# A change to a kernel

A Trainium2 kernel in raw Bass. Each change is traced through the code before it is run; then its result is given, and at the end why.

## The inputs

From the reference program:

~~~python
D_MODEL = 1024
BATCH = 1
SEQ = 1024
DEPTH = 1
CHUNK = 64
MIX_WIDTH = D_MODEL
CONV_WIDTH = MIX_WIDTH // 2
CONV_KERNEL = 31
HGRN_WIDTH = MIX_WIDTH - CONV_WIDTH
HGRN_HEAD_DIM = 128
HGRN_HEADS = HGRN_WIDTH // HGRN_HEAD_DIM
IN_WIDTH = 2 * CONV_WIDTH + 4 * HGRN_WIDTH
D_FF = -(-8 * D_MODEL // (3 * 256)) * 256
N_MOD = 6
EPS = 1e-6
kernel_name = "hymba_conformer_hgrn2_adaln_block"
_drawn_inputs = setup_inputs
def setup_inputs(seed: int = 0) -> dict:
    key = jax.random.key(seed)
    ks = jax.random.split(key, 20)
    nrm = lambda k, shape, s: jax.random.normal(k, shape, jnp.float32) * s
    gain = lambda k, shape: 1.0 + nrm(k, shape, 0.05)
    return {
        "x": nrm(ks[0], (BATCH, SEQ, D_MODEL), 1.0),
        "c": nrm(ks[1], (BATCH, D_MODEL), 1.0),
        "w_ada": nrm(ks[2], (DEPTH, D_MODEL, N_MOD * D_MODEL), D_MODEL ** -0.5),
        "b_ada": nrm(ks[3], (DEPTH, N_MOD * D_MODEL), 0.02),
        "g_pre_mix": gain(ks[4], (DEPTH, D_MODEL)),
        "g_post_mix": gain(ks[5], (DEPTH, D_MODEL)),
        "w_in": nrm(ks[6], (DEPTH, D_MODEL, IN_WIDTH), D_MODEL ** -0.5),
        "conv_w": nrm(ks[7], (DEPTH, CONV_KERNEL, CONV_WIDTH), CONV_KERNEL ** -0.5),
        "conv_b": nrm(ks[8], (DEPTH, CONV_WIDTH), 0.02),
        "conv_ln_g": gain(ks[9], (DEPTH, CONV_WIDTH)),
        "conv_ln_b": nrm(ks[10], (DEPTH, CONV_WIDTH), 0.02),
        "hgrn_lower_bounds": nrm(ks[11], (DEPTH, HGRN_WIDTH), 0.1),
        "hgrn_norm_g": gain(ks[12], (DEPTH, HGRN_HEAD_DIM)),
        "w_out": nrm(ks[13], (DEPTH, MIX_WIDTH, D_MODEL), MIX_WIDTH ** -0.5),
        "g_pre_ffn": gain(ks[14], (DEPTH, D_MODEL)),
        "g_post_ffn": gain(ks[15], (DEPTH, D_MODEL)),
        "w_ffn_in": nrm(ks[16], (DEPTH, D_MODEL, 2 * D_FF), D_MODEL ** -0.5),
        "w_ffn_out": nrm(ks[17], (DEPTH, D_FF, D_MODEL), D_FF ** -0.5),
    }
def setup_inputs(seed=0):
    import zlib
    import numpy as np
    out = dict(_drawn_inputs(seed))
    spreads = {}
    factors = {'conv_b': 6.503, 'conv_ln_g': 2.985, 'conv_ln_b': 8.0, 'hgrn_norm_g': 3.073}
    for name, (base, spread) in spreads.items():
        noise = np.random.default_rng([zlib.crc32(name.encode()), seed]).standard_normal(out[name].shape)
        drawn = base * np.exp(spread * noise) if base else spread * noise
        out[name] = __import__('jax').numpy.asarray(drawn.astype(out[name].dtype))
    for name, factor in factors.items():
        out[name] = (out[name] * factor).astype(out[name].dtype)
    return out
~~~

## The kernel

This version passes the check below. Parts that the changes do not touch are left out, as marked.

~~~python
from contextlib import ExitStack
import concourse.bass as bass
from concourse import mybir
F32 = mybir.dt.float32
F32R = mybir.dt.float32r
BF16 = mybir.dt.bfloat16
I32 = mybir.dt.int32
ALU = mybir.AluOpType
ACT = mybir.ActivationFunctionType
AX_X = mybir.AxisListType.X
ds = bass.ds
P = 128
D = 1024
S = 1024
KT = D // P
TT = S // P
HALF = 512
CHUNK = 64
TAPS = 31
HEADS = 4
# ... lines 21 to 24 left out
EPS = 1e-6
LEVELS = [64, 32, 16, 8, 4, 2]
RAW = 2
WS = 3
N_IN = 6 * 4
N_OUT = KT
N_FFN = 3 * FFT
# ... lines 32 to 44 stand in the diff
class Tally:
    def __init__(self, eng, sem):
        self.eng, self.sem, self.base, self.turn, self.per, self.n = eng, sem, 0, 0, 0, 0
    def done(self, instruction):
        instruction.then_inc(self.sem, 1)
        self.n += 1
    def wait(self, behind=0):
        self.eng.wait_ge(self.sem, self.base + self.turn * self.per + self.n - behind)
    def last(self):
        return self.sem, self.base + self.turn * self.per + self.n
    def enter(self, turn, per):
        self.base, self.turn, self.per, self.n = self.base + self.n, turn, per, 0
    def leave(self, turns):
        assert self.n == self.per, (self.n, self.per)
        self.base, self.turn, self.per, self.n = self.base + self.per * turns, 0, 0, 0
def build(nc, t_in, out):
# ... lines 61 to 70 left out
    with ctx:
        def sem(name):
            return ctx.enter_context(nc.semaphore(name))
        def group(specs):
            made = []
            with ExitStack() as place:
                for name, shape, dt in specs:
                    made.append(place.enter_context(nc.sbuf_tensor(name, shape, dt)))
            return made
        def keep(name, shape, dt=F32):
            return ctx.enter_context(nc.sbuf_tensor(name, shape, dt))
        ident = keep("ident", [P, P])
        ones = keep("ones", [P, P])
        masks = keep("masks", [P, len(LEVELS), P])
# ... lines 85 to 87 left out
        vec = keep("vec", [P, ROWS])
# ... lines 89 to 98 left out
        ss = keep("ss", [P, 4, TT])
        rs = keep("rs", [P, 4, TT])
        ggb = keep("ggb", [P, D])
        raw = keep("raw", [P, RAW, D])
# ... lines 103 to 112 stand in the diff
        hb_lo = keep("hb_lo", [P, 4, S], F32R)
# ... lines 114 to 126 stand in the diff
        full1, = group([("full1", [P, 2, HALF], F32)])
        _, _, gate, ufull, u_hi, u_lo = group([
            ("yt_", [P, KT, S], F32), ("x1_", [P, TT, D], F32), ("gate", [P, S], F32),
            ("ufull", [P, S], F32), ("u_hi", [P, 2, S], F32R), ("u_lo", [P, 2, S], F32R)])
        _, _, tail_tmp = group([("yt__", [P, KT, S], F32), ("x1__", [P, TT, D], F32),
                                ("tail_tmp", [P, 2, D], F32)])
        pair = [ctx.enter_context(nc.psum_tensor(f"pair{i}", [P, S], F32)) for i in range(4)]
        def bank(i):
            return pair[i // 2][:, (i % 2) * HALF:(i % 2 + 1) * HALF]
# ... lines 136 to 156 left out
        gate_sig = sem("gate_sig")
        q_evac = sem("q_evac")
        og_evac = sem("og_evac")
        vt_evac = sem("vt_evac")
        z_evac = sem("z_evac")
        u_evac = sem("u_evac")
        ada_loaded = [sem(f"ada_loaded{i}") for i in range(2)]
        ada_used = sem("ada_used")
        modt_summed = sem("modt_summed")
        modt_ready = sem("modt_ready")
        z_log = sem("z_log")
        tap_done = sem("tap_done")
        y_stored = sem("y_stored")
        og_stored = sem("og_stored")
        v_turned = sem("v_turned")
        v_ready = sem("v_ready")
# ... lines 173 to 181 stand in the diff
        ln_dve = sem("ln_dve")
        ln_act = sem("ln_act")
        mt_ready = sem("mt_ready")
        ggb_pe = sem("ggb_pe")
# ... lines 186 to 191 left out
        ufull_ready = sem("ufull_ready")
        uhi_ready = sem("uhi_ready")
        u_ready = sem("u_ready")
        down_ready = sem("down_ready")
# ... lines 196 to 203 stand in the diff
                eng.wait_ge(s_, n)
            eng.sem_inc(passed, 1)
        block = ctx.enter_context(nc.Block())
        @block.sync
        def _(sp):
# ... lines 209 to 235 left out
            sp.wait_ge(og_stored, 16 * HEADS + 16 * CREDIT)
            sp.wait_ge(y_stored, 16 * CT + 16 * CREDIT)
            sp.wait_ge(v_ready, HEADS + CREDIT)
            for par in range(2):
# ... lines 240 to 248 stand in the diff
            for n in range(ahead, N_OUT):
                load(N_IN + n, w_out_d[:, :, n * P:(n + 1) * P], N_IN + n - 1)
            G0 = N_IN + N_OUT
            load(G0, w_up_d[:, :, 0:P], G0 - 1)
# ... lines 253 to 269 left out
        def _(pool):
# ... lines 271 to 289 left out
            def split(j, loads, free):
                apart(pool, (raw_loaded[j % RAW], loads), *([(w_used, free)] if free is not None else []))
                hi, lo, src = w_hi[:, j % WS, :], w_lo[:, j % WS, :], raw[:, j % RAW, :]
                me.done(pool.tensor_copy(hi, src))
                me.wait()
# ... lines 295 to 309 stand in the diff
            for s_ in (og_evac, vt_evac, v_ready):
                act.sem_inc(s_, CREDIT)
            for s_ in (og_stored, y_stored):
                act.sem_inc(s_, 16 * CREDIT)
            def root_mean_square(src, junk, col, which, count):
                me.done(act.activation(junk, src, ACT.Square, accum_out=ss[:, which, col:col + 1]))
                me.wait()
                return act.activation(rs[:, which, col:col + 1], ss[:, which, col:col + 1], ACT.Sqrt,
                                      scale=1.0 / count, bias=EPS)
            act.wait_ge(vec_ready, 2)
            act.activation(cond[:, :], vec[:, ROW_C:ROW_C + KT], ACT.Silu).then_inc(cond_ready, 1)
# ... lines 321 to 331 left out
            def hi_parts(call, full):
                for g in range(16):
# ... lines 334 to 336 left out
                    act.activation(dst, full[:, g % 2, :], ACT.Copy).then_inc(hi_ready, 1)
            hi_parts(0, full0)
            act.wait_ge(h_ready, 16)
            with act.Fori(0, 4) as t:
                me.enter(t, 3)
                for j in range(KT):
# ... lines 343 to 350 stand in the diff
                apart(act, me.last())
                me.done(act.activation(b[:, t, :], b[:, t, :], ACT.Exp, scale=-1.0))
                apart(act, me.last())
                act.activation(b[:, t, :], b[:, t, :], ACT.Ln, bias=1.0).then_inc(z_log, 1)
                apart(act, (w_used, t * 6 + 4))
                act.activation(q[:, t, :], pair[1][:, :], ACT.Silu).then_inc(q_evac, 1)
                act.wait_ge(w_used, t * 6 + 5)
                act.wait_ge(og_stored, t * 16 + 16 * CREDIT)
                act.activation(ogt[:, :], pair[0][:, :], ACT.Silu).then_inc(og_evac, 1)
                act.wait_ge(og_evac, t + 1 + CREDIT)
                act.dma_start(og_spill[:, t, :], ogt[:, :]).then_inc(og_stored, 16)
                act.wait_ge(w_used, t * 6 + 6)
                act.activation(vt[:, :], pair[1][:, :], ACT.Copy).then_inc(vt_evac, 1)
                apart(act, (v_turned, t + 1))
                act.activation(v[:, :, ds(t * P, P)], pair[2][:, :].rearrange("s (c n) -> s c n", n=P),
                               ACT.Copy).then_inc(v_ready, 1)
# ... lines 367 to 404 stand in the diff
                    act.wait_ge(ln_pe, 1 + t - 1)
                act.activation(ln_sq[:, t % 2, :], y4[:, t, :], ACT.Square).then_inc(ln_act, 1)
            act.wait_ge(ln_pe, 1 + CT)
            me.done(act.activation(ln_rs[:, :], pair[1][:, :], ACT.Ln, scale=1.0 / (CT * P), bias=EPS))
            me.wait()
            act.activation(ln_rs[:, :], ln_rs[:, :], ACT.Exp, scale=-0.5).then_inc(ln_act, 1)
            for t in range(CT):
                act.wait_ge(ln_dve, CT + t + 1 + max(0, t - 1))
                act.activation(ln_f[:, t % 2, :], y4[:, t, :], ACT.Silu, scale=vec[:, ROW_LNG + t:ROW_LNG + t + 1],
                               bias=vec[:, ROW_LNB + t:ROW_LNB + t + 1]).then_inc(ln_act, 1)
# ... lines 415 to 456 left out
            silu_gate(FFT - 1, 6 * (FB - 1) + F0 + 3)
            u_hi_part(FFT - 1, 1)
            for i in range(TT):
                tail_norm(1, i)
# ... lines 461 to 467 stand in the diff
            me.done(dve.memset(scan_keep[:, 0:S:CHUNK], 0.0))
            dve.wait_ge(vec_turned, 1)
            dve.tensor_copy(vec[:, :], pair[3][:, 0:ROWS]).then_inc(vec_ready, 1)
            me.done(dve.tensor_copy(conv_w_col[:, :], pair[3][:, P:P + TAPS * CT]))
            dve.wait_ge(vec_ready, 1)
            lbv = vec[:, ROW_LB:ROW_LB + HEADS]
            dve.tensor_tensor(lb_tmp[:, 0, :], lbv, lbv, ALU.subtract).then_inc(vec_ready, 1)
# ... lines 475 to 504 left out
            def modulate(call, full, shift):
                def lo(g):
                    kt, half = g // 2, g % 2
                    dve.wait_ge(hi_ready, 16 * call + g + 1)
                    cols = slice(half * HALF, (half + 1) * HALF)
# ... lines 510 to 527 left out
            with dve.Fori(0, 4) as t:
# ... lines 529 to 535 left out
                for j in range(KT):
# ... lines 537 to 539 left out
                    else:
                        dve.wait_ge(ada_used, t * KT + j + CREDIT)
                        i_ = dve.scalar_tensor_tensor(out=acc[:, :], in0=ada[:, j % 2, :], scalar=cond[:, j:j + 1],
                                                      in1=acc[:, :], op0=ALU.mult, op1=ALU.add)
                    i_.then_inc(ada_used, 1)
# ... lines 545 to 552 stand in the diff
                        for h in range(2):
                            dst = y[:, h * HALF:(h + 1) * HALF]
                            src = u[:, h * HALF + j:h * HALF + j + HALF]
                            if j == 0:
                                i_ = dve.tensor_scalar(dst, src, tile_w[:, 0:1], tile_cols[:, 0:1], ALU.mult, ALU.add)
                            else:
                                dve.wait_ge(tap_done, t * 2 * TAPS + (2 * j + h - 1) + CREDIT)
                                i_ = dve.scalar_tensor_tensor(out=dst, in0=src, scalar=tile_w[:, j:j + 1], in1=dst,
                                                              op0=ALU.mult, op1=ALU.add)
                            i_.then_inc(tap_done, 1)
# ... lines 563 to 576 left out
            dve.wait_ge(modt_ready, 4 + CREDIT)
            dve.scalar_tensor_tensor(out=gs[:, 1, :], in0=mod[:, 32:40], scalar=1.0,
                                     in1=vec[:, ROW_GPRE2:ROW_GPRE2 + KT], op0=ALU.add, op1=ALU.mult).then_inc(mod_ready, 1)
            dve.tensor_tensor(gg[:, 0, :], mod[:, 16:24], vec[:, ROW_GPOST1:ROW_GPOST1 + KT], ALU.mult).then_inc(mod_ready, 1)
            dve.tensor_tensor(gg[:, 1, :], mod[:, 40:48], vec[:, ROW_GPOST2:ROW_GPOST2 + KT], ALU.mult).then_inc(mod_ready, 1)
            me.wait()
            dve.wait_ge(w_used, N_IN)
            dve.wait_ge(v_ready, HEADS + CREDIT)
            dve.wait_ge(og_stored, 16 * HEADS + 16 * CREDIT)
# ... lines 586 to 677 stand in the diff
                                         op0=ALU.mult, op1=ALU.add).then_inc(ln_dve, 1)
            dve.wait_ge(ln_act, CT + 1)
            def ln_lo(t):
                dve.wait_ge(ln_act, CT + 1 + 2 * (t + 1))
                dve.tensor_tensor(ha_lo[:, t, :], ln_f[:, t % 2, :], ha_hi[:, t, :], ALU.subtract).then_inc(ln_dve, 1)
            for t in range(CT):
                dve.tensor_tensor(y4[:, t, :], y4[:, t, :], ln_rs[:, :], ALU.mult).then_inc(ln_dve, 1)
# ... lines 685 to 745 left out
        def _(pe):
# ... lines 747 to 768 left out
            def split_product(dst, slot, w_cols, x_hi, x_lo, first, last):
                wh, wl = w_hi[:, slot, w_cols], w_lo[:, slot, w_cols]
                steps = [(wh, x_hi), (wh, x_lo), (wl, x_hi)]
                for s_, (w, x) in enumerate(steps):
                    for half in range(2):
                        cols = slice(half * HALF, (half + 1) * HALF)
                        i_ = pe.matmul(dst[:, cols], w, x[:, cols], start=first and s_ == 0, stop=last and s_ == 2)
                return i_
            def project(dst, slot):
                for kt in range(KT):
                    hi, lo = (ha_hi, ha_lo) if kt < 4 else (hb_hi, hb_lo)
                    i_ = split_product(dst, slot, slice(kt * P, (kt + 1) * P), hi[:, kt % 4, :], lo[:, kt % 4, :],
                                       kt == 0, kt == KT - 1)
# ... lines 782 to 788 stand in the diff
                    project(pair[j % 2], j % WS).then_inc(w_used, 1)
                    if j == 2:
                        pe.wait_ge(ada_used, t * KT + KT + CREDIT)
                        pe.wait_ge(modt_ready, t + CREDIT)
                        column_sums(acc, pair[3][:, 288:288 + KT], KT).then_inc(modt_summed, 1)
                pe.wait_ge(vt_evac, t + 1 + CREDIT)
                pe.wait_ge(v_ready, t + CREDIT)
                for c in range(TT):
                    i_ = pe.transpose(pair[2][:, c * P:(c + 1) * P], vt[:, c * P:(c + 1) * P], ident[:, :])
# ... lines 798 to 845 stand in the diff
                    cols = slice(half * HALF, (half + 1) * HALF)
                    i_ = pe.matmul(pair[0][:, cols], ones[:, :], y4[:, t, cols], start=t == 0, stop=t == CT - 1)
            i_.then_inc(ln_pe, 1)
            for t in range(CT):
                pe.wait_ge(ln_act, t + 1)
                for half in range(2):
                    cols = slice(half * HALF, (half + 1) * HALF)
                    i_ = pe.matmul(pair[1][:, cols], ones[:, :], ln_sq[:, t % 2, cols], start=t == 0, stop=t == CT - 1)
                i_.then_inc(ln_pe, 1)
            def gg_rows(call):
                for n in range(KT):
                    i_ = pe.matmul(pair[3][:, n * P:(n + 1) * P], gg[:, call, n:n + 1].to_broadcast([P, P]), ident[:, :],
# ... lines 858 to 864 stand in the diff
                pe.wait_ge(w_split, need)
                if free is not None:
                    pe.wait_ge(mt_ready, free)
                project(pair[j], slot).then_inc(w_used, 1)
# ... lines 869 to 940 left out
~~~

## The check

Each version is built for the chip and then run in the instruction-level simulator with its race detector on. The run must end, and the outputs must be finite and agree with the reference within bounds. A version can fail by a data race, a semaphore race, a deadlock, NaN or inf, wrong values, a read of memory that it has not written, or a refusal by the build. The simulator fills memory that was never written with NaN and refuses most reads of bytes that still belong to an earlier tile. The race detector takes semaphore waits and drains, with what follows from them, as order. Queue order serves between TensorE's matmuls and transposes, except in the row-tile case below; on another engine it does not order a compute instruction's write after an earlier compute instruction's read, whatever the distance. It also counts as data races, when nothing orders them, two engines on one PSUM bank and 32-partition quadrant, reads included; two matmuls from different row tiles of one tiling mode into one bank and quadrant; and two Pool instructions in which different Q7 cores both read or both write the same 16 partitions, the cores being counted from each operand's start partition. A wait on an engine's compute instruction covers its earlier compute instructions. Most reads of SBUF or PSUM bytes last written under another tensor's name are refused, padding included.

## Change 1, to the kernel above

~~~diff
--- before.py
+++ after.py
@@ -32,13 +32,15 @@
 N_CHUNKS = N_IN + N_OUT + N_FFN
 ROW_C, ROW_GPRE1, ROW_GPOST1, ROW_GPRE2, ROW_GPOST2 = 0, 8, 16, 24, 32
 ROW_BADA, ROW_CB, ROW_LNG, ROW_LNB, ROW_LB, ROW_NG, ROWS = 40, 88, 92, 96, 100, 104, 105
-AT_DVE = ["DKD", "D0", "KD", "QE", "D1", "XL0", "X0", "D2", "XL1", "X1", "PD", "P0", "D3", "XL2", "X2", "P1",
-          "D4", "XL3", "X3", "P2", "D5", "XL4", "X4", "P3", "XL5", "X5", "P4", "ST1", "ST1", "ST1", "ST1", "P5",
-          "SS", "ST0", "ST0", "ST0", "ST0", "ON", "MIX", "LO"]
-AT_ACT = ["KC", "VC", "EKD", "EB", "EL0", "E0", "EL1", "E1", "EL2", "E2", "KDT", "EL3", "E3", "EL4", "E4",
-          "EL5", "E5", "SQ", "LN", "RSTD", "HI"]
-AT_PE = ["KDT", "DIAG", "S0", "S1", "S2", "S3", "S4", "S5", "C0", "C1", "O", "OT"]
-AT_DVE0 = 2
+POOL_F = ["DKD", "D0", "KD", "QE", "D1", "D2", "D3", "D4", "D5"]
+POOL_B = ["LO"]
+ACT_F = ["KC", "VC", "EKD", "EB", "EL0", "E0", "EL1", "E1", "KDT", "EL2", "E2", "EL3", "E3", "EL4", "E4", "EL5", "E5"]
+ACT_B = ["SQ", "LN", "RSTD", "HI"]
+DVE_F = ["XL0", "X0", "XL1", "X1", "PD", "P0", "XL2", "X2", "P1", "XL3", "X3", "P2", "XL4", "X4", "P3",
+         "XL5", "X5", "P4"] + ["ST1"] * 4 + ["ST0"] * 4 + ["P5"]
+DVE_B = ["SS", "ON", "MIX"]
+PE_F = ["KDT", "DIAG", "S0", "S1", "S2", "C0", "C1", "S3", "S4", "S5"]
+PE_B = ["O", "OT"]
 VEC_LOADS = 12
 CREDIT = 1
 LN_DVE = 3 * CT
@@ -103,10 +105,10 @@
         w_hi = keep("w_hi", [P, WS, D], F32R)
         w_lo = keep("w_lo", [P, WS, D], F32R)
         w2k = [P, HEADS, P]
-        xr, dd, ee, qe, kd, kc, kdt, vc, sq, on = group([
-            ("xr", [P, 3, HEADS, P], F32), ("dd", [P, 2, HEADS, P], F32), ("ee", [P, 2, HEADS, P], F32),
-            ("qe", w2k, F32), ("kd", w2k, F32), ("kc", w2k, F32), ("kdt", w2k, F32), ("vc", w2k, F32),
-            ("sq", w2k, F32), ("on", w2k, F32)])
+        xr, dd, ee, qe, kd, kc, kdt, vc = group([
+            ("xr", [P, 3, HEADS, P], F32), ("dd", [P, 3, HEADS, P], F32), ("ee", [P, 3, HEADS, P], F32),
+            ("qe", [P, 2, HEADS, P], F32), ("kd", w2k, F32), ("kc", w2k, F32), ("kdt", w2k, F32),
+            ("vc", [P, 2, HEADS, P], F32)])
         ha_hi = keep("ha_hi", [P, 4, S], F32R)
         ha_lo = keep("ha_lo", [P, 4, S], F32R)
         hb_hi = keep("hb_hi", [P, 4, S], F32R)
@@ -114,13 +116,14 @@
         x0, ada0, acc0, _, full0 = group([("x0", [P, TT, D], F32), ("ada0", [P, 3, 2 * D], F32),
                                           ("acc0", [P, 2 * D], F32), ("pad0", [P, 16], F32),
                                           ("full0", [P, 2, HALF], F32)])
-        q, k, b, v, u, y, ogt, vt, ada, acc = group([
+        q, k, b, v, u, y, ogt, vt, ada, acc, sg = group([
             ("q", [P, HEADS, S], F32), ("k", [P, HEADS, S], F32), ("b", [P, HEADS, S], F32),
             ("v", [P, TT, HEADS * P], F32), ("u", [P, S + TAPS - 1], F32), ("y", [P, S], F32),
-            ("ogt", [P, S], F32), ("vt", [P, S], F32), ("ada", [P, 2, D], F32), ("acc", [P, D], F32)])
-        _, pmat, state, ogc, mixf, eb = group([
-            ("qkbv", [P, 4 * HEADS * S], F32), ("pmat", w2k, F32), ("state", [P, 2, HEADS, P], F32),
-            ("ogc", [P, 2, HEADS, P], F32), ("mixf", w2k, F32), ("eb", w2k, F32)])
+            ("ogt", [P, S], F32), ("vt", [P, S], F32), ("ada", [P, 2, D], F32), ("acc", [P, D], F32),
+            ("sg", [P, S], F32)])
+        _, pmat, state, ogc, mixf, eb, sq, on = group([
+            ("qkbv", [P, 4 * HEADS * S], F32), ("pmat", [P, 2, HEADS, P], F32), ("state", [P, 4, HEADS, P], F32),
+            ("ogc", [P, 2, HEADS, P], F32), ("mixf", w2k, F32), ("eb", w2k, F32), ("sq", w2k, F32), ("on", w2k, F32)])
         y4, ln_sq, ln_rs, ln_f = group([("y4", [P, CT, S], F32), ("ln_sq", [P, 2, S], F32),
                                         ("ln_rs", [P, S], F32), ("ln_f", [P, 2, S], F32)])
         mt, x1, xs = group([("mt", [P, KT, S], F32), ("x1", [P, TT, D], F32), ("xs", [P, TT, D], F32)])
@@ -173,9 +176,11 @@
         act_self = sem("act_self")
         dve_self = sem("dve_self")
         pool_self = sem("pool_self")
-        at_act = sem("at_act")
-        at_dve = sem("at_dve")
-        at_pe = sem("at_pe")
+        at_pool_f, at_pool_b = sem("at_pool_f"), sem("at_pool_b")
+        at_act_f, at_act_b = sem("at_act_f"), sem("at_act_b")
+        at_dve_f, at_dve_b = sem("at_dve_f"), sem("at_dve_b")
+        at_pe_f, at_pe_b = sem("at_pe_f"), sem("at_pe_b")
+        at_clear = sem("at_clear")
         ogc_loaded = [sem(f"ogc_loaded{i}") for i in range(2)]
         y4_loaded = sem("y4_loaded")
         ln_pe = sem("ln_pe")
@@ -196,8 +201,31 @@
         y_added = sem("y_added")
         yt_zero = sem("yt_zero")
         out_stored = sem("out_stored")
-        def after(order, turn, name, before=0):
-            return turn * len(order) + (before + len(order) - order[::-1].index(name))
+        def after(order, turn, name):
+            return turn * len(order) + (len(order) - order[::-1].index(name))
+        lists = {at_pool_f: POOL_F, at_pool_b: POOL_B, at_act_f: ACT_F, at_act_b: ACT_B,
+                 at_dve_f: DVE_F, at_dve_b: DVE_B, at_pe_f: PE_F, at_pe_b: PE_B}
+        def event(s_, turn, name):
+            return s_, after(lists[s_], turn, name)
+        class Signals:
+            def __init__(self, s_):
+                self.s_, self.given = s_, []
+            def __call__(self, name, i_):
+                i_.then_inc(self.s_, 1)
+                self.given.append(name)
+            def close(self):
+                assert self.given == lists[self.s_], self.given
+        def attention_steps(eng, step):
+            step(0, None, 0)
+            with eng.Fori(1, TT - 2, 2) as i:
+                step(i, i + (-1), 1)
+                step(i + 1, i, 0)
+            step(TT - 1, TT - 2, 1)
+            step(None, TT - 1, 0)
+        def score_bank(n):
+            return bank((0, 1, 7)[(n + 1) % 3])
+        def ogc_count(turn, par):
+            return 8 * (turn + (2 - par))
         passed = sem("passed")
         def apart(eng, *waits):
             for s_, n in waits:
@@ -240,9 +268,9 @@
                 sp.dma_start(ogc[:, par], og_spill[:, :, par * P:(par + 1) * P]).then_inc(ogc_loaded[par], 16)
             with sp.Fori(2, TT - 1, 2) as c:
                 for par in range(2):
-                    apart(sp, (at_dve, after(AT_DVE, c + (par - 2), "MIX", AT_DVE0)))
+                    apart(sp, event(at_dve_b, c + (par - 2), "MIX"))
                     sp.dma_start(ogc[:, par], og_spill[:, :, ds(c * P + par * P, P)]).then_inc(ogc_loaded[par], 16)
-            sp.wait_ge(at_dve, after(AT_DVE, TT - 1, "LO", AT_DVE0))
+            sp.wait_ge(*event(at_pool_b, TT - 1, "LO"))
             sp.dma_start(y4[:, :, :], y_spill).then_inc(y4_loaded, 16)
             sp.wait_ge(ln_dve, LN_DVE)
             sp.dma_start(x1[:, :, :], x_d).then_inc(x1_loaded, 16)
@@ -295,15 +323,57 @@
                 pool.tensor_tensor(lo, src, hi, ALU.subtract).then_inc(w_split, 1)
             for j in range(6):
                 split(j, 16 * (j // RAW + 1), None if j < WS else j - WS + 1)
-            turns = N_CHUNKS // 6 - 1
-            with pool.Fori(1, turns + 1) as r:
-                me.enter(r + (-1), 6)
-                for j in range(6):
-                    split(j, r * 16 * (6 // RAW) + 16 * (j // RAW + 1), r * 6 + (j - WS + 1))
-            me.leave(turns)
-            for j in range(N_CHUNKS % 6):
-                g = 6 * (turns + 1) + j
-                split(j, 16 * (g // RAW + 1), g - WS + 1)
+            def split_rounds(first, turns):
+                r0 = first // 6
+                with pool.Fori(r0, r0 + turns) as r:
+                    me.enter(r + (-r0), 6)
+                    for j in range(6):
+                        split(j, r * 16 * (6 // RAW) + 16 * (j // RAW + 1), r * 6 + (j - WS + 1))
+                me.leave(turns)
+            def split_some(first, last):
+                for g in range(first, last):
+                    split(g % 6, 16 * (g // RAW + 1), g - WS + 1)
+            split_rounds(6, 3)
+            split_some(N_IN, N_IN + WS)
+            def step(i, back, par):
+                if i is not None:
+                    signal = Signals(at_pool_f)
+                    cols = ds(i * P, P)
+                    if isinstance(i, int) and i == 0:
+                        pool.wait_ge(at_clear, 1)
+                    else:
+                        apart(pool, event(at_act_f, i - 1, "E5"))
+                    bch = b[:, :, cols].rearrange("p h (g c) -> p h g c", c=CHUNK)
+                    signal("DKD", pool.tensor_tensor(dd[:, 2].rearrange("p h (g c) -> p h g c", c=CHUNK), bch,
+                                                     bch[:, :, :, CHUNK - 1:CHUNK].to_broadcast([P, HEADS, 2, CHUNK]),
+                                                     ALU.subtract))
+                    def diff(n):
+                        size = LEVELS[n]
+                        bv = b[:, :, cols].rearrange("p h (g c) -> p h g c", c=size)
+                        ref = bv[:, :, :, size // 2 - 1:size // 2].to_broadcast([P, HEADS, P // size, size])
+                        signal(f"D{n}", pool.tensor_tensor(dd[:, n % 3].rearrange("p h (g c) -> p h g c", c=size),
+                                                           bv, ref, ALU.subtract))
+                    diff(0)
+                    apart(pool, event(at_act_f, i, "EKD"))
+                    if not (isinstance(i, int) and i == 0):
+                        apart(pool, event(at_pe_f, i - 1, "KDT"))
+                    signal("KD", pool.tensor_tensor(kd[:, :, :], k[:, :, cols], ee[:, 2], ALU.mult))
+                    apart(pool, event(at_act_f, i, "EB"))
+                    signal("QE", pool.tensor_tensor(qe[:, par], q[:, :, cols], eb[:, :, :], ALU.mult))
+                    for n in range(1, 6):
+                        if n >= 3:
+                            apart(pool, event(at_act_f, i, f"E{n - 3}"))
+                        diff(n)
+                    signal.close()
+                if back is not None:
+                    signal = Signals(at_pool_b)
+                    cols = ds(back * P, P)
+                    apart(pool, event(at_act_b, back, "HI"))
+                    signal("LO", pool.tensor_tensor(hb_lo[:, :, cols], mixf[:, :, :], hb_hi[:, :, cols], ALU.subtract))
+            attention_steps(pool, step)
+            split_some(N_IN + WS, N_IN + 6)
+            split_rounds(N_IN + 6, (N_CHUNKS - N_IN - 6) // 6)
+            split_some(N_CHUNKS - N_CHUNKS % 6, N_CHUNKS)
         @block.scalar
         def _(act):
             me = Tally(act, act_self)
@@ -343,8 +413,8 @@
                     act.wait_ge(ada_used, t * KT + max(0, j - 1) + CREDIT)
                     act.dma_start(ada[:, j % 2, :], w_ada_d[:, j, ds(t * D + 2 * D, D)]).then_inc(ada_loaded[j % 2], 16)
                 act.wait_ge(w_used, t * 6 + 1)
-                act.wait_ge(tap_done, t * 2 * TAPS + CREDIT)
-                act.activation(u[:, TAPS - 1:], pair[0][:, :], ACT.Sigmoid).then_inc(gate_sig, 1)
+                act.wait_ge(u_evac, t + CREDIT)
+                act.activation(sg[:, :], pair[0][:, :], ACT.Sigmoid).then_inc(gate_sig, 1)
                 apart(act, (w_used, t * 6 + 3))
                 me.done(act.activation(k[:, t, :], pair[0][:, :], ACT.Sigmoid, scale=-1.0))
                 me.done(act.activation(b[:, t, :], pair[0][:, :], ACT.Abs))
@@ -367,38 +437,53 @@
                 act.wait_ge(tap_done, t * 2 * TAPS + 2 * TAPS + CREDIT)
                 act.dma_start(y_spill[:, t, :], y[:, :]).then_inc(y_stored, 16)
             me.leave(4)
-            act.wait_ge(at_dve, AT_DVE0)
+            act.wait_ge(at_clear, 1)
             act.wait_ge(v_ready, HEADS + CREDIT)
-            with act.Fori(0, TT) as c:
-                order = []
-                def signal(name, i_):
-                    i_.then_inc(at_act, 1)
-                    order.append(name)
-                def dve_done(name):
-                    act.wait_ge(at_dve, after(AT_DVE, c, name, AT_DVE0))
-                cols = ds(c * P, P)
-                signal("KC", act.activation(kc[:, :, :], k[:, :, cols], ACT.Copy))
-                signal("VC", act.activation(vc[:, :, :], v[:, c, :].rearrange("s (h n) -> s h n", n=P), ACT.Copy))
-                dve_done("DKD")
-                signal("EKD", act.activation(ee[:, 1], dd[:, 1], ACT.Exp, scale=-1.0))
-                signal("EB", act.activation(eb[:, :, :], b[:, :, cols], ACT.Exp))
-                for n, size in enumerate(LEVELS):
-                    dve_done(f"D{n}")
-                    if n == 3:
-                        act.wait_ge(at_pe, after(AT_PE, c, "KDT"))
-                        signal("KDT", act.activation(kdt[:, :, :], bank(2).rearrange("s (h n) -> s h n", n=P), ACT.Copy))
-                    dv, ev = (w[:, n % 2].rearrange("p h (g s c) -> p (h g) s c", s=2, c=size // 2) for w in (dd, ee))
-                    signal(f"EL{n}", act.activation(ev[:, :, 0, :], dv[:, :, 0, :], ACT.Exp, scale=-1.0))
-                    signal(f"E{n}", act.activation(ev[:, :, 1, :], dv[:, :, 1, :], ACT.Exp))
-                act.wait_ge(at_pe, after(AT_PE, c, "O"))
-                signal("SQ", act.activation(sq[:, :, :], bank(5).rearrange("s (h n) -> s h n", n=P), ACT.Square))
-                dve_done("SS")
-                signal("LN", act.activation(rs[:, 2, 0:4], ss[:, 2, 0:4], ACT.Ln, scale=1.0 / P, bias=EPS))
-                act.wait_ge(at_act, after(AT_ACT, c, "LN"))
-                signal("RSTD", act.activation(rs[:, 2, 4:8], rs[:, 2, 0:4], ACT.Exp, scale=-0.5))
-                apart(act, (at_dve, after(AT_DVE, c, "MIX", AT_DVE0)))
-                signal("HI", act.activation(hb_hi[:, :, cols], mixf[:, :, :], ACT.Copy))
-                assert order == AT_ACT, order
+            def step(i, back, par):
+                if i is not None:
+                    first = isinstance(i, int) and i == 0
+                    signal = Signals(at_act_f)
+                    cols = ds(i * P, P)
+                    if not first:
+                        apart(act, event(at_pe_f, i - 1, "DIAG"))
+                    signal("KC", act.activation(kc[:, :, :], k[:, :, cols], ACT.Copy))
+                    signal("VC", act.activation(vc[:, par], v[:, i, :].rearrange("s (h n) -> s h n", n=P), ACT.Copy))
+                    act.wait_ge(*event(at_pool_f, i, "DKD"))
+                    if not first:
+                        act.wait_ge(*event(at_dve_f, i - 1, "ST0"))
+                    signal("EKD", act.activation(ee[:, 2], dd[:, 2], ACT.Exp, scale=-1.0))
+                    signal("EB", act.activation(eb[:, :, :], b[:, :, cols], ACT.Exp))
+                    def decay(n):
+                        act.wait_ge(*event(at_pool_f, i, f"D{n}"))
+                        if n >= 3:
+                            act.wait_ge(*event(at_dve_f, i, f"X{n - 3}"))
+                        dv, ev = (w[:, n % 3].rearrange("p h (g s c) -> p (h g) s c", s=2, c=LEVELS[n] // 2)
+                                  for w in (dd, ee))
+                        signal(f"EL{n}", act.activation(ev[:, :, 0, :], dv[:, :, 0, :], ACT.Exp, scale=-1.0))
+                        signal(f"E{n}", act.activation(ev[:, :, 1, :], dv[:, :, 1, :], ACT.Exp))
+                    decay(0)
+                if back is not None:
+                    signal_b = Signals(at_act_b)
+                    act.wait_ge(*event(at_pe_b, back, "O"))
+                    signal_b("SQ", act.activation(sq[:, :, :], bank(5).rearrange("s (h n) -> s h n", n=P), ACT.Square))
+                if i is not None:
+                    decay(1)
+                    act.wait_ge(*event(at_pe_f, i, "KDT"))
+                    signal("KDT", act.activation(kdt[:, :, :], bank(2).rearrange("s (h n) -> s h n", n=P), ACT.Copy))
+                if back is not None:
+                    act.wait_ge(*event(at_dve_b, back, "SS"))
+                    signal_b("LN", act.activation(rs[:, 2, 0:4], ss[:, 2, 0:4], ACT.Ln, scale=1.0 / P, bias=EPS))
+                    act.wait_ge(*event(at_act_b, back, "LN"))
+                    signal_b("RSTD", act.activation(rs[:, 2, 4:8], rs[:, 2, 0:4], ACT.Exp, scale=-0.5))
+                if i is not None:
+                    for n in range(2, 6):
+                        decay(n)
+                    signal.close()
+                if back is not None:
+                    apart(act, event(at_dve_b, back, "MIX"))
+                    signal_b("HI", act.activation(hb_hi[:, :, ds(back * P, P)], mixf[:, :, :], ACT.Copy))
+                    signal_b.close()
+            attention_steps(act, step)
             for t in range(CT):
                 act.wait_ge(ln_dve, t + 1)
                 if t >= 2:
@@ -461,7 +546,7 @@
         @block.vector
         def _(dve):
             me = Tally(dve, dve_self)
-            for s_ in (tap_done, ada_used, modt_ready, y_added):
+            for s_ in (tap_done, ada_used, modt_ready, y_added, u_evac):
                 dve.sem_inc(s_, CREDIT)
             me.done(dve.memset(scan_keep[:, :], 1.0))
             me.wait()
@@ -545,8 +630,8 @@
                 me.wait()
                 dve.wait_ge(gate_sig, t + 1)
                 dve.wait_ge(w_used, t * 6 + 2)
-                dve.tensor_tensor(u[:, TAPS - 1:], u[:, TAPS - 1:], pair[1][:, :], ALU.mult).then_inc(u_evac, 1)
-                dve.wait_ge(u_evac, t + 1)
+                dve.tensor_tensor(u[:, TAPS - 1:], sg[:, :], pair[1][:, :], ALU.mult).then_inc(u_evac, 1)
+                dve.wait_ge(u_evac, t + 1 + CREDIT)
                 dve.wait_ge(y_stored, t * 16 + 16 * CREDIT)
                 def taps(lo, hi):
                     for j in range(lo, hi):
@@ -586,92 +671,80 @@
             dve.wait_ge(y_stored, 16 * CT + 16 * CREDIT)
             dve.wait_ge(v_turned, 4)
             dve.wait_ge(consts_ready, 3)
-            dve.memset(pmat[:, :, :], 0.0).then_inc(at_dve, 1)
-            dve.memset(state[:, :, :, :], 0.0).then_inc(at_dve, 1)
-            dve.wait_ge(at_dve, 2)
-            with dve.Fori(0, TT // 2) as half_c:
-                for par in range(2):
-                    c = half_c * 2 + par
-                    order = []
-                    def emit(name, i_):
-                        i_.then_inc(at_dve, 1)
-                        order.append(name)
-                    def own(name):
-                        dve.wait_ge(at_dve, after(AT_DVE, c, name, AT_DVE0))
-                    def act_done(name):
-                        dve.wait_ge(at_act, after(AT_ACT, c, name))
-                    def pe_done(name):
-                        dve.wait_ge(at_pe, after(AT_PE, c, name))
-                    cols = ds(c * P, P)
-                    bch = b[:, :, cols].rearrange("p h (g c) -> p h g c", c=CHUNK)
-                    emit("DKD", dve.tensor_tensor(dd[:, 1].rearrange("p h (g c) -> p h g c", c=CHUNK), bch,
-                                                  bch[:, :, :, CHUNK - 1:CHUNK].to_broadcast([P, HEADS, 2, CHUNK]), ALU.subtract))
-                    def diff(n):
-                        size = LEVELS[n]
-                        bv = b[:, :, cols].rearrange("p h (g c) -> p h g c", c=size)
-                        ref = bv[:, :, :, size // 2 - 1:size // 2].to_broadcast([P, HEADS, P // size, size])
-                        emit(f"D{n}", dve.tensor_tensor(dd[:, n % 2].rearrange("p h (g c) -> p h g c", c=size), bv, ref, ALU.subtract))
-                    def scaled(n):
-                        size = LEVELS[n]
-                        act_done(f"E{n}")
-                        ev, xv, kv, qv = (w.rearrange("p h (g s c) -> p h g s c", s=2, c=size // 2)
-                                          for w in (ee[:, n % 2], xr[:, n % 3], k[:, :, cols], q[:, :, cols]))
-                        emit(f"XL{n}", dve.tensor_tensor(xv[:, :, :, 0, :], kv[:, :, :, 0, :], ev[:, :, :, 0, :], ALU.mult))
-                        emit(f"X{n}", dve.tensor_tensor(xv[:, :, :, 1, :], qv[:, :, :, 1, :], ev[:, :, :, 1, :], ALU.mult))
-                    def place(name, mask, src):
-                        emit(name, dve.copy_predicated(pmat[:, :, :],
-                                                       mask.bitcast(I32).unsqueeze(1).to_broadcast([P, HEADS, P]),
-                                                       src.rearrange("s (h n) -> s h n", n=P)))
-                    def level_in(n):
-                        apart(dve, (at_pe, after(AT_PE, c, f"S{n}")), (at_dve, after(AT_DVE, c, f"P{n - 1}" if n else "PD", AT_DVE0)))
-                        place(f"P{n}", masks[:, n, :], bank((n + 1) % 2))
-                    diff(0)
-                    act_done("EKD")
-                    emit("KD", dve.tensor_tensor(kd[:, :, :], k[:, :, cols], ee[:, 1], ALU.mult))
-                    act_done("EB")
-                    emit("QE", dve.tensor_tensor(qe[:, :, :], q[:, :, cols], eb[:, :, :], ALU.mult))
-                    diff(1)
-                    scaled(0)
-                    diff(2)
-                    scaled(1)
-                    apart(dve, (at_pe, after(AT_PE, c, "DIAG")))
-                    place("PD", ident[:, :], bank(0))
-                    level_in(0)
-                    diff(3)
-                    scaled(2)
-                    level_in(1)
-                    diff(4)
-                    scaled(3)
-                    level_in(2)
-                    diff(5)
-                    scaled(4)
-                    level_in(3)
-                    scaled(5)
-                    level_in(4)
-                    pe_done("C0")
-                    for h in range(HEADS):
-                        emit("ST1", dve.scalar_tensor_tensor(out=state[:, 1, h, :], in0=state[:, 0, h, :],
-                                                             scalar=eb[:, h, CHUNK - 1:CHUNK], in1=bank(3)[:, h * P:(h + 1) * P],
-                                                             op0=ALU.mult, op1=ALU.add))
-                    level_in(5)
-                    act_done("SQ")
-                    emit("SS", dve.tensor_reduce(ss[:, 2, 0:4], sq[:, :, :], AX_X, ALU.add))
-                    pe_done("O")
-                    own("ST1")
-                    for h in range(HEADS):
-                        emit("ST0", dve.scalar_tensor_tensor(out=state[:, 0, h, :], in0=state[:, 1, h, :],
-                                                             scalar=eb[:, h, P - 1:P], in1=bank(4)[:, h * P:(h + 1) * P],
-                                                             op0=ALU.mult, op1=ALU.add))
-                    act_done("RSTD")
-                    emit("ON", dve.tensor_tensor(on[:, :, :], bank(5).rearrange("s (h n) -> s h n", n=P),
-                                                 rs[:, 2, 4:8].unsqueeze(2).to_broadcast([P, HEADS, P]), ALU.mult))
-                    pe_done("OT")
-                    dve.wait_ge(ogc_loaded[par], half_c * 16 + 16)
-                    emit("MIX", dve.scalar_tensor_tensor(out=mixf[:, :, :], in0=bank(6).rearrange("p (h n) -> p h n", n=P),
-                                                         scalar=vec[:, ROW_NG:ROW_NG + 1], in1=ogc[:, par], op0=ALU.mult, op1=ALU.mult))
-                    act_done("HI")
-                    emit("LO", dve.tensor_tensor(hb_lo[:, :, cols], mixf[:, :, :], hb_hi[:, :, cols], ALU.subtract))
-                    assert order == AT_DVE, order
+            dve.memset(pmat[:, :, :, :], 0.0)
+            dve.memset(state[:, 0, :, :], 0.0).then_inc(at_clear, 1)
+            dve.wait_ge(at_clear, 1)
+            def step(i, back, par):
+                def on_front(s_, name):
+                    dve.wait_ge(*event(s_, i, name))
+                if i is not None:
+                    signal = Signals(at_dve_f)
+                    cols = ds(i * P, P)
+                if back is not None:
+                    signal_b = Signals(at_dve_b)
+                def scaled(n):
+                    if i is None:
+                        return
+                    on_front(at_act_f, f"E{n}")
+                    ev, xv, kv, qv = (w.rearrange("p h (g s c) -> p h g s c", s=2, c=LEVELS[n] // 2)
+                                      for w in (ee[:, n % 3], xr[:, n % 3], k[:, :, cols], q[:, :, cols]))
+                    signal(f"XL{n}", dve.tensor_tensor(xv[:, :, :, 0, :], kv[:, :, :, 0, :], ev[:, :, :, 0, :], ALU.mult))
+                    signal(f"X{n}", dve.tensor_tensor(xv[:, :, :, 1, :], qv[:, :, :, 1, :], ev[:, :, :, 1, :], ALU.mult))
+                def place(n):
+                    if i is None:
+                        return
+                    waits = [event(at_pe_f, i, f"S{n}" if n >= 0 else "DIAG")]
+                    if n >= 0:
+                        waits.append(event(at_dve_f, i, f"P{n - 1}" if n else "PD"))
+                    apart(dve, *waits)
+                    mask = masks[:, n, :] if n >= 0 else ident[:, :]
+                    signal(f"P{n}" if n >= 0 else "PD",
+                           dve.copy_predicated(pmat[:, par], mask.bitcast(I32).unsqueeze(1).to_broadcast([P, HEADS, P]),
+                                               score_bank(n).rearrange("s (h n) -> s h n", n=P)))
+                scaled(0)
+                if back is not None:
+                    dve.wait_ge(*event(at_act_b, back, "SQ"))
+                    signal_b("SS", dve.tensor_reduce(ss[:, 2, 0:4], sq[:, :, :], AX_X, ALU.add))
+                scaled(1)
+                place(-1)
+                place(0)
+                if back is not None:
+                    dve.wait_ge(*event(at_act_b, back, "RSTD"))
+                    signal_b("ON", dve.tensor_tensor(on[:, :, :], bank(5).rearrange("s (h n) -> s h n", n=P),
+                                                     rs[:, 2, 4:8].unsqueeze(2).to_broadcast([P, HEADS, P]), ALU.mult))
+                scaled(2)
+                place(1)
+                scaled(3)
+                place(2)
+                if back is not None:
+                    dve.wait_ge(*event(at_pe_b, back, "OT"))
+                    dve.wait_ge(ogc_loaded[1 - par], ogc_count(back, 1 - par))
+                    if not (isinstance(back, int) and back == 0):
+                        dve.wait_ge(*event(at_pool_b, back - 1, "LO"))
+                    signal_b("MIX", dve.scalar_tensor_tensor(
+                        out=mixf[:, :, :], in0=bank(6).rearrange("p (h n) -> p h n", n=P),
+                        scalar=vec[:, ROW_NG:ROW_NG + 1], in1=ogc[:, 1 - par], op0=ALU.mult, op1=ALU.mult))
+                    signal_b.close()
+                scaled(4)
+                place(3)
+                scaled(5)
+                place(4)
+                if i is not None:
+                    for j in range(2):
+                        on_front(at_pe_f, f"C{j}")
+                        if j:
+                            on_front(at_dve_f, "ST1")
+                        elif not (isinstance(i, int) and i == 0):
+                            dve.wait_ge(*event(at_dve_f, i - 1, "ST0"))
+                        last = CHUNK * (j + 1) - 1
+                        for h in range(HEADS):
+                            signal("ST0" if j else "ST1", dve.scalar_tensor_tensor(
+                                out=state[:, (2 * par + j + 1) % 4, h, :], in0=state[:, 2 * par + j, h, :],
+                                scalar=eb[:, h, last:last + 1], in1=bank(3 + j)[:, h * P:(h + 1) * P],
+                                op0=ALU.mult, op1=ALU.add))
+                    place(5)
+                    signal.close()
+            attention_steps(dve, step)
             dve.wait_ge(ln_pe, 1)
             for t in range(CT):
                 dve.scalar_tensor_tensor(out=y4[:, t, :], in0=pair[0][:, :], scalar=-1.0 / (CT * P), in1=y4[:, t, :],
@@ -782,7 +855,7 @@
                 return i_
             pe.wait_ge(h_ready, 16)
             with pe.Fori(0, 4) as t:
-                free = [(og_evac, t + CREDIT), (vt_evac, t + CREDIT), (gate_sig, t + 1), (u_evac, t + 1), (z_evac, t + 1), (q_evac, t + 1)]
+                free = [(og_evac, t + CREDIT), (vt_evac, t + CREDIT), (gate_sig, t + 1), (u_evac, t + 1 + CREDIT), (z_evac, t + 1), (q_evac, t + 1)]
                 for j in range(6):
                     pe.wait_ge(w_split, t * 6 + (j + 1))
                     pe.wait_ge(*free[j])
@@ -798,48 +871,61 @@
                 i_.then_inc(v_turned, 1)
             pe.wait_ge(modt_ready, 4 + CREDIT)
             pe.wait_ge(v_ready, 4 + CREDIT)
-            with pe.Fori(0, TT) as c:
-                order = []
-                def signal(name, i_):
-                    i_.then_inc(at_pe, 1)
-                    order.append(name)
-                def dve_done(name):
-                    pe.wait_ge(at_dve, after(AT_DVE, c, name, AT_DVE0))
-                dve_done("KD")
-                for h in range(HEADS):
-                    i_ = pe.transpose(bank(2)[:, h * P:(h + 1) * P], kd[:, h, :], ident[:, :])
-                signal("KDT", i_)
-                pe.wait_ge(at_act, after(AT_ACT, c, "KC"))
-                for h in range(HEADS):
-                    i_ = pe.matmul(bank(0)[:, h * P:(h + 1) * P], kc[:, h, :], q[:, h, ds(c * P, P)], start=True, stop=True)
-                signal("DIAG", i_)
-                for n in range(len(LEVELS)):
-                    dve_done(f"X{n}")
-                    if n:
-                        dve_done("PD" if n == 1 else f"P{n - 2}")
+            def step(i, back, par):
+                def on_front(s_, name):
+                    pe.wait_ge(*event(s_, i, name))
+                if back is not None:
+                    signal_b = Signals(at_pe_b)
+                    bp = 1 - par
+                    pe.wait_ge(*event(at_pool_f, back, "QE"))
+                    pe.wait_ge(*event(at_dve_f, back, "P5"))
                     for h in range(HEADS):
-                        i_ = pe.matmul(bank((n + 1) % 2)[:, h * P:(h + 1) * P], xr[:, n % 3, h, :], xr[:, n % 3, h, :],
+                        o = bank(5)[:, h * P:(h + 1) * P]
+                        pe.matmul(o, pmat[:, bp, h, :], vc[:, bp, h, :], start=True, stop=False, skip_group_check=True)
+                        for j in range(2):
+                            rows = slice(j * CHUNK, (j + 1) * CHUNK)
+                            i_ = pe.matmul(o[rows, :], qe[:, bp, h, rows], state[:, 2 * bp + j, h, :], start=False,
+                                           stop=True, skip_group_check=True)
+                    signal_b("O", i_)
+                if i is not None:
+                    signal = Signals(at_pe_f)
+                    on_front(at_pool_f, "KD")
+                    for h in range(HEADS):
+                        i_ = pe.transpose(bank(2)[:, h * P:(h + 1) * P], kd[:, h, :], ident[:, :])
+                    signal("KDT", i_)
+                    on_front(at_act_f, "KC")
+                    for h in range(HEADS):
+                        i_ = pe.matmul(score_bank(-1)[:, h * P:(h + 1) * P], kc[:, h, :], q[:, h, ds(i * P, P)],
                                        start=True, stop=True)
-                    signal(f"S{n}", i_)
-                pe.wait_ge(at_act, after(AT_ACT, c, "KDT"))
-                for j in range(2):
-                    rows = slice(j * CHUNK, (j + 1) * CHUNK)
-                    for h in range(HEADS):
-                        i_ = pe.matmul(bank(3 + j)[:, h * P:(h + 1) * P], kdt[rows, h, :], vc[rows, h, :], start=True, stop=True)
-                    signal(f"C{j}", i_)
-                dve_done("P5")
-                for h in range(HEADS):
-                    o = bank(5)[:, h * P:(h + 1) * P]
-                    pe.matmul(o, pmat[:, h, :], vc[:, h, :], start=True, stop=False, skip_group_check=True)
-                    for j in range(2):
-                        rows = slice(j * CHUNK, (j + 1) * CHUNK)
-                        i_ = pe.matmul(o[rows, :], qe[:, h, rows], state[:, j, h, :], start=False, stop=True, skip_group_check=True)
-                signal("O", i_)
-                dve_done("ON")
+                    signal("DIAG", i_)
+                    for n in range(len(LEVELS)):
+                        on_front(at_dve_f, f"X{n}")
+                        if n >= 2:
+                            on_front(at_dve_f, "PD" if n == 2 else f"P{n - 3}")
+                        for h in range(HEADS):
+                            i_ = pe.matmul(score_bank(n)[:, h * P:(h + 1) * P], xr[:, n % 3, h, :], xr[:, n % 3, h, :],
+                                           start=True, stop=True)
+                        signal(f"S{n}", i_)
+                        if n == 1 and back is not None:
+                            turn_output(back, signal_b)
+                        if n == 2:
+                            on_front(at_act_f, "KDT")
+                            for j in range(2):
+                                rows = slice(j * CHUNK, (j + 1) * CHUNK)
+                                for h in range(HEADS):
+                                    i_ = pe.matmul(bank(3 + j)[:, h * P:(h + 1) * P], kdt[rows, h, :], vc[rows, par, h, :],
+                                                   start=True, stop=True)
+                                signal(f"C{j}", i_)
+                    signal.close()
+                elif back is not None:
+                    turn_output(back, signal_b)
+            def turn_output(back, signal_b):
+                pe.wait_ge(*event(at_dve_b, back, "ON"))
                 for h in range(HEADS):
                     i_ = pe.transpose(bank(6)[:, h * P:(h + 1) * P], on[:, h, :], ident[:, :])
-                signal("OT", i_)
-                assert order == AT_PE, order
+                signal_b("OT", i_)
+                signal_b.close()
+            attention_steps(pe, step)
             pe.wait_ge(y4_loaded, 16)
             for t in range(CT):
                 for half in range(2):
@@ -858,7 +944,7 @@
                                    start=True, stop=True)
                 i_.then_inc(ggb_pe, 1)
             pe.wait_ge(mod_ready, 4)
-            pe.wait_ge(at_dve, after(AT_DVE, TT - 1, "LO", AT_DVE0))
+            pe.wait_ge(*event(at_pool_b, TT - 1, "LO"))
             gg_rows(0)
             pe.wait_ge(ln_dve, LN_DVE)
             def out_tile(j, need, free, slot):
~~~

### Trace

1. The diff, in order.
   - Constants: one event list per engine becomes a front (`_F`) and a back (`_B`) list for Pool, Act, DVE and PE.
   - Work group over `ha_*`: `dd` and `ee` get three slots, `qe` and `vc` two. `sq` and `on` move out.
   - Main group gains `sg`. The overlay holds `pmat` x2, `state` x4, `sq`, `on`.
   - Semaphores: eight `at_*` and `at_clear`. Helpers: `event`, `Signals`, `attention_steps`, `score_bank`, `ogc_count`.
   - SP: waits on MIX and LO renamed.
   - Pool: `split` regrouped around a new attention step (DKD, D0-D5, KD, QE, LO).
   - Act: sigmoid gate goes to `sg`; attention is software-pipelined.
   - DVE: credit on `u_evac`; `u` computed from `sg`; attention pipelined.
   - PE: `u_evac` threshold; pipelined attention; score banks 0, 1, 7.
   - PE tail: waits for Pool's LO.

2. Space. The work group is `xr` 6144 + `dd` 6144 + `ee` 6144 + `qe` 4096 + `kd`/`kc`/`kdt` 6144 + `vc` 4096 = 32768 bytes. `ha_hi` plus `ha_lo` is 32768, so `hb_hi`, live through attention, is untouched. The main group is 65536 + 4216 + 4096*3 + 8192 + 4096 + 4096 = 98424, against 98304 for `mt`, `x1`, `xs`: 120 bytes of growth at the peak, plus padding. Printed keeps plus the group make about 205,600 of about 212,800; left-out keeps (`scan_keep` alone is 2048) prevent a full total, but no overflow shows.

3. Overlay. It runs from 65536 for 24576 bytes: `pmat` 0-4096, `state` to 12288, `ogc` to 16384, `mixf`, `eb`, `sq`, `on` to 24576. Beneath lie `u`, `y`, `ogt`, `vt`, `ada` (ending at 24696 before padding); `acc` is clear. `ogc` now lies over `vt`: SP waits for `v_ready, HEADS + CREDIT`, which follows the PE transposes reading `vt`. DVE waits `og_stored` and `y_stored` before its memsets. Only `state[:, 0]` is cleared; are slots 1-3 read unwritten? Chunk 0 writes 1 (ST1) then 2 (ST0), chunk 1 writes 3 then 0, each before being read. Both `pmat` slots are memset.

4. Gate. Removing Act's wait on `tap_done` raises a question: can DVE overwrite `u` while the previous turn's taps read it? Act ends each turn with `act.wait_ge(tap_done, t * 2 * TAPS + 2 * TAPS + CREDIT)` and only then issues the next sigmoid. DVE waits `gate_sig, t + 1` before writing `u`, so that chain orders it. `sg` reuse waits `u_evac, t + CREDIT`: t=0 takes the credit, t=1 needs 2. PE and DVE thresholds both gained the credit.

5. Pool's splits. `split_rounds(6, 3)` covers 6..23, `split_some` 24..26 (last needs `w_used` 24, all input projections). After attention 27..29, then r=5..15 covers 30..95 (N_CHUNKS = 24+8+66 = 98), then 96, 97. Slot g%6%3 equals g%3 and raw parity agrees. The Tally bases add up. Splitting 26 before attention needs chunk 26 loaded before SP enters its attention loop; `ahead` is in left-out lines. Nothing printed makes it less than 3.

6. Turns. `Fori(1, TT - 2, 2)` gives i=1,3,5, steps 1..6, then 7, then the back of 7. Parities match. `ogc_count` is 8*(c-p+2): c=0 gives 16, c=1 gives 16, c=2 gives 32, matching the loads. At i=1, MIX's wait on `back - 1` is (-1)*1+1 = 0, harmless. Each list matches its emission order, such as PE KDT, DIAG, S0, S1, S2, C0, C1, S3-S5. The code writes `i - 1` on a loop value where older lines write `+ (-1)`; no printed line shows subtraction refused.

7. `dd`/`ee`. Slot 2 serves DKD and D2: Pool waits EKD before KD, so D2 overwrites consumed data. Does E2 overwrite `ee[2]` while Pool's KD reads it? Act waits D2, which follows KD, and the wait covers KD. D3-D5 wait E0-E2; E3-E5 wait X0-X2. In the next turn DKD waits E5, and EKD waits ST0, which follows X5. EB over `eb` has ST0 from DVE, and Pool's QE(i-1) through the DKD wait.

8. Other SBUF reuse.
   - `kd`: Pool waits PE's KDT(i-1), which also covers O(i-2) on `qe[par]`.
   - `kc`, `vc[par]`: Act waits DIAG(i-1), after O(i-2).
   - `kdt`: Act waits KDT(i), after C1(i-1).
   - `xr`: scaled(3), (4), (5) come after DVE's waits on S1, S2, S3, freeing S0, S1, S2.
   - `state`: ST0(1) writes slot 0, and O(0) reads slots 0 and 1; ST0 waits C1(1), behind O(0) on PE.
   - `pmat[par]`: PD(i) waits DIAG(i), behind O(i-1).
   - `sq`, `ss`, `rs`: LN waits SS; SS waits the next SQ, behind LN; HI waits MIX, behind ON.
   - `mixf`: MIX waits LO of the earlier chunk, itself after HI.
   - `on`: MIX waited OT.

9. PSUM. Scores use banks 0,1,7,0,1,7,0 for DIAG..S5. S2 waits PD, S3 P0, S4 P1, S5 P2. The next turn starts after P5, which frees banks 0, 1, 7, 3, 4. Bank 5 is rewritten after ON (behind SQ), bank 6 after ON(back), which follows MIX(back-1). Bank 2 is rewritten after C0 waited Act's KDT. The Trainium skill has GpSimd unable to touch PSUM: all Pool operands here are SBUF. C0 and C1 use different row tiles, but in banks 3 and 4.

10. Deadlock, middle turn i=3. PE's O(2) needs QE(2), P5(2). Pool DKD(3) needs E5(2); EKD needs ST0(2); KD then EB, QE, D1 proceed. Act's SQ needs only O(2). DVE SS, then scaled(1), PD, P0 (S0 from X0), ON after RSTD. PE passes S1, takes ON, issues OT, then S2. MIX(2) needs OT(2) and LO(1), which needs HI(1), which needs MIX(1): all earlier. HI comes after every decay. No cycle. The final step has only back parts, each produced in order.

11. Exit. SP and PE wait LO at turn 7, value 8. LO follows HI, MIX, OT and every front event, so `y4` over `q` and `gg_rows` over banks 6 and 7 are ordered.

12. Weighing. No fault follows from printed lines. The riskiest new access is DVE's write of `u` with the old tap wait gone, closed by Act's end-of-turn `tap_done` wait; residual doubts are `ahead` and `i - 1`. The forecast is a pass.

Verdict before the run: it passes the check (chance of passing: 80 in 100).

### Result

The version passed the check.

## Why change 1 passed

A near version failed with a data race:

~~~text
RaceCondition: Single-core race (core 0)
WRITE(mixf) without proper synchronization with prior op READ(mixf) which is Pool instruction #161, but this WRITE is only synchronized with Pool instructions through #160.
Prior Instruction I-736 :  PL TensorTensor out=[dt.float32r@hb_lo_set+768:[[4096, 128], [1024, 4], [1, 128]]] in=[dt.float32@mixf_set:[[512, 128], [1, 512]], dt.float32r@hb_hi_set+768:[[4096, 128], [1024, 4], [1, 128]]] op=AluOpType.subtract  update:S[at_pool_b]++1
[cut]
~~~

From that version to this one:

~~~diff
--- before.py
+++ after.py
@@ -720,4 +720,6 @@
                     dve.wait_ge(*event(at_pe_b, back, "OT"))
                     dve.wait_ge(ogc_loaded[1 - par], ogc_count(back, 1 - par))
+                    if not (isinstance(back, int) and back == 0):
+                        dve.wait_ge(*event(at_pool_b, back - 1, "LO"))
                     signal_b("MIX", dve.scalar_tensor_tensor(
                         out=mixf[:, :, :], in0=bank(6).rearrange("p (h n) -> p h n", n=P),
~~~

`mixf` has one slot. DVE writes it in MIX, Act reads it in HI and Pool reads it in LO, so MIX of one chunk must follow LO of the chunk before. The deciding rule comes from the check: order comes from semaphore waits and drains, with what follows from them.

While a front chunk runs, that order already follows. MIX sits after `place(2)`, which waits for S2 of chunk `i`. S2 needs X2, X2 needs E2, and E2 needs D2, which Pool issues after LO of chunk `i - 2`.

The last call, `step(None, TT - 1, 0)`, has no front part, so MIX of chunk 7 has no such chain to LO of chunk 6. There `dve.wait_ge(*event(at_pool_b, back - 1, "LO"))` waits for 6 * 1 + 1 = 7 and orders it.

The near version lacks just that guarded wait. Its message names the reading instruction I-736, whose output is at `hb_lo_set+768`; 768 / 128 = 6, so it is LO of chunk 6. The write has no id, but MIX is the only printed writer of `mixf`, so it is likely MIX of chunk 7. Pool #160, the last one synchronized, is likely D5 of chunk 7, issued directly before that LO.

On a chip. No chip run of this version is shown, and a pass in the simulator leaves that open.

The trace in hindsight. The forecast was right. Step 8 decided it with "MIX waits LO of the earlier chunk, itself after HI", the wait whose absence raced. It did not say that only the last call depends on this wait, and step 12 named the write of `u` as the riskiest access instead. That access is closed too, through `tap_done`, Act and `gate_sig`.

The recounts hold: 98424 and 98304 bytes, splits to chunk 97, the `ogc` counts 16, 16 and 32, and 0 for MIX's wait at i = 1.

Step 5 left `ahead` open and step 6 left `i - 1` open; for this check the pass settles both. The space sum in step 2 rested on left-out keeps, and the build accepted it.

To carry over. When a loop is software-pipelined, check the reuse of each single-slot buffer in the final call without a front part, since an order that only the front's waits supplied by the way is gone there and has to be supplied otherwise, as here by a wait of its own.
